# A change to a kernel

A Trainium2 kernel in Tile for eight cores. Each change is traced through the code before it is run; then its result is given, and at the end why.

## The inputs

From the reference program:

~~~python
D_MODEL = 2048
BATCH = 1
SEQ = 256
DEPTH = 2
N_MIXERS = 2
N_A = (DEPTH + 1) // 2
N_B = DEPTH // 2
EPS = 1e-6
LRU_W = D_MODEL
RG_BLOCK = 128
RG_HEADS = LRU_W // RG_BLOCK
CONV_W = 4
CONV_PAD_L = 1
CONV_PAD_R = CONV_W - 1 - CONV_PAD_L
C_RG = 8.0
NA_HEAD_DIM = 128
NA_HEADS = D_MODEL // NA_HEAD_DIM
GRID_W = 64
WIN_H = 8
WIN_W = 16
D_FF = 4 * D_MODEL
PLE_DIM = 256
kernel_name = "hybrid_rglru_natten_encoder"
_drawn_inputs = setup_float32
def setup_float32(seed: int = 0) -> dict:
    key = jax.random.key(0)
    ks = jax.random.split(key, 24)
    def nrm(k, shape, scale):
        return jax.random.normal(k, shape, jnp.float32) * scale
    x = nrm(ks[0], (BATCH, SEQ, D_MODEL), 1.0)
    p = nrm(ks[1], (DEPTH, BATCH, SEQ, PLE_DIM), 1.0)
    norm_mix = 1.0 + nrm(ks[2], (DEPTH, D_MODEL), 0.05)
    norm_mlp = 1.0 + nrm(ks[3], (DEPTH, D_MODEL), 0.05)
    norm_ple = 1.0 + nrm(ks[4], (DEPTH, D_MODEL), 0.05)
    norm_final = 1.0 + nrm(ks[5], (D_MODEL,), 0.05)
    rg_w_in = nrm(ks[6], (N_A, D_MODEL, 2 * LRU_W), D_MODEL ** -0.5)
    rg_conv_w = nrm(ks[7], (N_A, CONV_W, LRU_W), CONV_W ** -0.5)
    rg_conv_b = nrm(ks[8], (N_A, LRU_W), 0.01)
    rg_gate_a_w = nrm(ks[9], (N_A, 2, RG_HEADS, RG_BLOCK, RG_BLOCK), RG_BLOCK ** -0.5)
    rg_gate_a_b = nrm(ks[10], (N_A, 2, LRU_W), 0.01)
    rg_gate_x_w = nrm(ks[11], (N_A, 2, RG_HEADS, RG_BLOCK, RG_BLOCK), RG_BLOCK ** -0.5)
    rg_gate_x_b = nrm(ks[12], (N_A, 2, LRU_W), 0.01)
    a_c = jax.random.uniform(ks[13], (N_A, 2, LRU_W), jnp.float32, minval=0.9, maxval=0.999)
    s_lam = a_c ** (1.0 / C_RG)
    rg_lambda = jnp.log(s_lam) - jnp.log1p(-s_lam)
    rg_w_out = nrm(ks[14], (N_A, LRU_W, D_MODEL), LRU_W ** -0.5)
    na_w_qkv = nrm(ks[15], (N_B, D_MODEL, 3 * D_MODEL), D_MODEL ** -0.5)
    na_rpb = nrm(ks[16], (N_B, NA_HEADS, 2 * WIN_H - 1, 2 * WIN_W - 1), 0.1)
    na_w_out = nrm(ks[17], (N_B, D_MODEL, D_MODEL), D_MODEL ** -0.5)
    mlp_w1 = nrm(ks[18], (DEPTH, D_MODEL, D_FF), D_MODEL ** -0.5)
    mlp_w2 = nrm(ks[19], (DEPTH, D_FF, D_MODEL), D_FF ** -0.5)
    ple_w_gate = nrm(ks[20], (DEPTH, D_MODEL, D_MODEL), D_MODEL ** -0.5)
    ple_w_proj = nrm(ks[21], (DEPTH, PLE_DIM, D_MODEL), PLE_DIM ** -0.5)
    return {
        "x": x, "p": p,
        "norm_mix": norm_mix, "norm_mlp": norm_mlp, "norm_ple": norm_ple, "norm_final": norm_final,
        "rg_w_in": rg_w_in, "rg_conv_w": rg_conv_w, "rg_conv_b": rg_conv_b,
        "rg_gate_a_w": rg_gate_a_w, "rg_gate_a_b": rg_gate_a_b,
        "rg_gate_x_w": rg_gate_x_w, "rg_gate_x_b": rg_gate_x_b,
        "rg_lambda": rg_lambda, "rg_w_out": rg_w_out,
        "na_w_qkv": na_w_qkv, "na_rpb": na_rpb, "na_w_out": na_w_out,
        "mlp_w1": mlp_w1, "mlp_w2": mlp_w2,
        "ple_w_gate": ple_w_gate, "ple_w_proj": ple_w_proj,
    }
def setup_float32(seed=0):
    import zlib
    import numpy as np
    out = dict(_drawn_inputs(seed))
    spreads = {}
    factors = {'norm_ple': 7.283, 'rg_gate_a_b': 52.603, 'rg_gate_x_b': 29.653, 'na_rpb': 5.695}
    for name, (base, spread) in spreads.items():
        noise = np.random.default_rng([zlib.crc32(name.encode()), seed]).standard_normal(out[name].shape)
        drawn = base * np.exp(spread * noise) if base else spread * noise
        out[name] = __import__('jax').numpy.asarray(drawn.astype(out[name].dtype))
    for name, factor in factors.items():
        out[name] = (out[name] * factor).astype(out[name].dtype)
    return out
def setup_inputs():
    return {k: jnp.asarray(v).astype(jnp.bfloat16) for k, v in setup_float32(0).items()}
~~~

## The kernel

This version passes the check below. Parts that the changes do not touch are left out, as marked.

~~~python
import math
from contextlib import ExitStack
import numpy as np
from concourse import mybir
import concourse.bass as bass
from concourse.masks import make_identity
bf = mybir.dt.bfloat16
f32 = mybir.dt.float32
AF = mybir.ActivationFunctionType
OP = mybir.AluOpType
AX = mybir.AxisListType
ALL = ("core_a", "core_b", "hbm")
# ... lines 13 to 20 stand in the diff
        "norm_mlp": (None, ALL),
        "norm_ple": (None, ALL),
        "norm_final": (ALL,),
# ... lines 24 to 45 left out
def kernel(tc, ins, outs):
    nc = tc.nc
    V, S, P, T, Y = nc.vector, nc.scalar, nc.gpsimd, nc.tensor, nc.sync
    es = ExitStack()
    with es:
# ... lines 51 to 56 left out
        def mk(name, shape, dt=bf, tag=None, bufs=None):
            if tag is None:
                return sb.tile(shape, dt, name=name)
            return sb.tile(shape, dt, name=name, tag=tag, bufs=bufs)
        def ringtile():
            return ring.tile([128, 4096], bf, name="wt", tag="wt")
        def bank():
            return pmm.tile([128, 512], f32, name="mm", tag="mm")
        def sbank(dt=f32):
            return psm.tile([128, 512 if dt == f32 else 1024], dt, name="sm", tag="sm")
        QS = [slice(q * 64, (q + 1) * 64) for q in range(4)]
        Q2 = [slice((q % 2) * 64, (q % 2 + 1) * 64) for q in range(4)]
        HALF = [slice(0, 128), slice(128, 256)]
# ... lines 70 to 80 left out
        S.dma_start(out=gm_rows[:], in_=ins["norm_mix"][0].rearrange("(k p) -> k p", p=128))
        vecA = mk("vecA", [14, 128])
        S.dma_start(out=vecA[10:14, :], in_=ins["rg_lambda"][0].rearrange("d (k p) -> (d k) p", p=128))
        S.dma_start(out=vecA[0:8, :], in_=ins["rg_conv_w"][0].rearrange("d (k p) -> (d k) p", p=128))
        S.dma_start(out=vecA[8:10, :], in_=ins["rg_conv_b"].rearrange("d (k p) -> (d k) p", p=128))
        loads = []
        def pump(n, after=None):
            for _ in range(min(n, len(loads))):
                i = loads.pop(0)()
                if after is not None:
                    tc.add_manual_dep(i.ins, after.ins.name, mybir.DependencyInfo(mybir.DependencyClass.Sync, mybir.DependencyReason.DATA), reason="paced load")
        class Weights:
            def __init__(self, src, k, cols, width, pieces=8):
                self.t = None
                self.left = pieces
                st = k // pieces
                for i in range(pieces):
                    loads.append(lambda i=i: self.load(src, k, cols, i * st, st))
# ... lines 99 to 107 left out
        def load_cols(src, cols, pieces=8):
            return Weights(src, 16, cols, 256, pieces)
        def load_w1(l):
            return [load_cols(ins["mlp_w1"][l], slice(j * 256, (j + 1) * 256)) for j in range(4)]
# ... lines 112 to 118 left out
        for gi, nm in enumerate(("rg_gate_a_w", "rg_gate_x_w")):
            load_small(gw[:, gi], ins[nm][0].rearrange("d h i j -> i d h j"))
        wyg = load_cols(w_in, own(D), 4)
        xo = mk("xo", [128, 2, 256], bf, "xo", 1)
        load_small(xo[:], xr_[:, :, own(0)])
        vecB = mk("vecB", [12, 128])
        load_small(vecB[0:2, :], ins["norm_mix"][1, own(0)].rearrange("(k p) -> k p", p=128))
# ... lines 126 to 139 stand in the diff
        rpd = dr.tile([30, 128], bf, name="rpd")
        V.memset(rp[:], 0.0)
        load_small(maskt[:], maskd[:, :])
        load_small(rp[:, 48:79], ins["na_rpb"][0].rearrange("h r c -> (h r) c"))
        w2 = load_w2(0)
# ... lines 145 to 151 left out
        w1b = load_w1(1)
        w2b = load_w2(1)
# ... lines 154 to 156 left out
        one1 = mk("one1", [128, 1], f32)
        V.memset(one1[:], 1.0)
        warm = mk("warm", [128, 4], f32)
        S.activation(warm[:, 0:1], one1[:], AF.Exp)
        idb = mk("idb", [128, 128])
        make_identity(nc, idb[:])
        idf = mk("idf", [128, 128], f32)
        V.tensor_copy(idf[:], idb[:])
        onf = mk("onf", [128, 128], f32)
        V.memset(onf[:], 1.0)
        onb = mk("onb", [128, 256])
        V.memset(onb[:], 1.0)
        mh = mk("mh", [128, 2], f32)
# ... lines 170 to 175 left out
        for gi, nm in enumerate(("rg_gate_a_b", "rg_gate_x_b")):
            P.dma_start(out=gbz[0:1, gi], in_=ins[nm].rearrange("o d (h j) -> o d h j", h=2))
        def dummy(n, rhs=None):
            ps = sbank()
            r = wz[:] if rhs is None else rhs
            for i in range(n):
                T.matmul(ps[:, 0:r.shape[-1]], wz[:, 0:128], r, start=True, stop=True)
                r = wz[:]
# ... lines 184 to 192 stand in the diff
            s = cc.sems[sem_i[0]]
            sem_i[0] += 1
# ... lines 195 to 249 stand in the diff
            V.tensor_copy(dst, ps[:, 0:n])
        gmT = mk("gmT", [128, 16], f32)
        vA = mk("vA", [128, 14], f32)
        rows_to(gmT[:], gm_rows[:], 16)
        rows_to(vA[:], vecA[:], 14)
# ... lines 255 to 257 left out
        V.scalar_tensor_tensor(out=la_[:], in0=lam, scalar=-1.0, in1=lam, op0=OP.mult, op1=OP.min)
        S.activation(le[:], la_[:], AF.Exp)
        V.tensor_scalar(out=nl[:], in0=lam, scalar1=-1.0, scalar2=0.0, op0=OP.mult, op1=OP.max)
# ... lines 261 to 273 left out
        for q in range(4):
            for k2 in range(2):
                tp = pmm.tile([128, 1024], bf, name="mm", tag="mm")
# ... lines 277 to 287 left out
        V.tensor_tensor_reduce(out=junk[:, 1, 1536:2048], in0=xt[:, 1, 1536:2048], in1=xt[:, 1, 1536:2048], scale=1.0, scalar=0.0, op0=OP.mult, op1=OP.add, accum_out=ssq[:, 1, 3:4])
# ... lines 289 to 295 left out
        V.tensor_scalar(out=ss1[:], in0=ss0[:], scalar1=1.0 / D, scalar2=EPS, op0=OP.mult, op1=OP.add)
        P.tensor_tensor(out=r00[:], in0=ss1[:], in1=mh[:], op=OP.pow)
        dg0 = [mk("dg", [128, 128], f32, "dg", 2) for _ in range(2)]
        for hf in range(2):
            V.tensor_scalar(out=dg0[hf][:], in0=idf[:], scalar1=r00[:, hf:hf + 1], scalar2=None, op0=OP.mult)
        zps = [bank() for _ in range(2)]
# ... lines 302 to 308 stand in the diff
        zsb = [mk("zsb", [128, 256], f32, "pe", 4) for _ in range(2)]
        for c in range(2):
            V.tensor_copy(zsb[c][:], zps[c][:, 0:256])
        rsp = sbank()
        for hf in range(2):
# ... lines 314 to 321 left out
        tr, ti = [r0[:, c] for c in range(2)], [r0[:, 2 + c] for c in range(2)]
        th, av = [r1[:, c] for c in range(2)], [r1[:, 2 + c] for c in range(2)]
        gx, sq_, uu, hh = [[r2_[:, 2 * i + c] for c in range(2)] for i in range(4)]
        xc = [mk(f"xc{c}", [128, 256]) for c in range(2)]
        ygf = [mk(f"ygf{c}", [128, 256], f32) for c in range(2)]
        sqy = [mk(f"sqy{c}", [128, 256], f32, "pe", 4) for c in range(2)]
        gl = [mk(f"gl{c}", [128, 256]) for c in range(2)]
        yb = [mk(f"yb{c}", [128, 256]) for c in range(2)]
# ... lines 330 to 334 left out
        V.tensor_tensor(out=l2[:], in0=l2[:], in1=msk[:], op=OP.add)
        V.tensor_tensor(out=l2[:], in0=l2[:], in1=l3[:], op=OP.mult)
# ... lines 337 to 341 left out
        V.tensor_tensor(out=l2[:], in0=l2[:], in1=le[:], op=OP.mult)
        V.tensor_tensor(out=l2[:], in0=l2[:], in1=nl[:], op=OP.add)
        V.tensor_scalar(out=sp4[:], in0=l2[:], scalar1=4.0, scalar2=None, op0=OP.mult)
        ev = []
# ... lines 346 to 351 left out
        for c in range(2):
            for gi in range(2):
# ... lines 354 to 356 left out
                ev.append(S.activation(flat((tr, ti)[gi][c]), gp[:], AF.Tanh, scale=0.5))
            if c == 0:
                for cc_ in range(2):
                    yg_mm(cc_, 0, 4)
        for c in range(2):
# ... lines 362 to 368 stand in the diff
            yg_mm(c, 4, 16)
        V.tensor_tensor(out=tr[0], in0=av[0], in1=av[0], op=OP.mult)
        ev.append(V.scalar_tensor_tensor(out=th[0], in0=tr[0], scalar=1.0, in1=th[0], op0=OP.add, op1=OP.mult))
# ... lines 372 to 376 left out
        def gelu_out(c):
            S.activation(sqy[c][:], sqy[c][:], AF.Tanh, scale=4 * CG)
        V.tensor_tensor(out=tr[1], in0=av[1], in1=av[1], op=OP.mult)
        ev.append(V.scalar_tensor_tensor(out=th[1], in0=tr[1], scalar=1.0, in1=th[1], op0=OP.add, op1=OP.mult))
        gelu_in(0)
# ... lines 382 to 389 stand in the diff
            V.tensor_tensor_scan(out=hh[c][:, 0], data0=av[c][:, 0], data1=uu[c][:, 0], initial=0.0, op0=OP.mult, op1=OP.add)
# ... lines 391 to 418 stand in the diff
            tp = sbank(bf)
            for kk in range(2):
                for hf in range(2):
                    T.transpose(tp[:, kk * 256 + hf * 128:kk * 256 + hf * 128 + 128], pt[:, l, hf, kk * 128:(kk + 1) * 128], idb[:])
            S.activation(pT[l][:].rearrange("p a b -> p (a b)"), tp[:, 0:512], AF.Copy)
        def ple_mm(l):
            pps = bank()
            for m in range(2):
# ... lines 427 to 432 stand in the diff
                P.tensor_scalar(out=t[:, m, :], in0=h[:, m, :], scalar1=g[m], scalar2=1.0, op0=OP.mult, op1=OP.mult)
            return t
        h0g = gain("h0g", h0, gmlp[0], 256)
        h0q = [h0[:, :, QS[q]] for q in range(4)]
        h0gq = [h0g[:, :, QS[q]] for q in range(4)]
        class Mixer:
            def __init__(self, name, w, src, hq, hgq, g, dsts):
                self.__dict__.update(locals())
                self.ps = [bank() for _ in range(4)]
                self.hn = [mk(f"{name}h{q}", [128, 2, 64], f32, f"h{'b' if name == 'h1' else 'd'}{q}", 1) for q in range(4)]
                self.pl = [mk(f"{name}pl{q}", [128, 2, 64], bf, f"pl{q}", 2) for q in range(4)]
                self.st = Stat(name)
            def mm(self, c, q):
                for r in range(8):
                    for m in range(2):
# ... lines 448 to 460 stand in the diff
                self.b1 = [None] * 4
# ... lines 462 to 470 stand in the diff
                    self.b1[q] = bank()
                ps = self.b1[q]
                for jj in range(2):
                    j = 2 * j2 + jj
                    for k in range(16):
                        i = T.matmul(ps[:, j * 64:(j + 1) * 64], self.w1[j2][:, k, jj * 128:(jj + 1) * 128], self.src[q][:, k // 2, (k % 2) * 64:(k % 2 + 1) * 64], start=k == 0, stop=k == 15)
                ar = mk("ar", [128, 128], f32, "arr", 3)
# ... lines 478 to 508 stand in the diff
                for r in range(8):
                    T.matmul(self.rps[:, 0:128], idb[:], exr[q][:, r, :], start=r == 0, stop=r == 7)
            def red_ev(self, q):
# ... lines 512 to 526 stand in the diff
                self.red_ev(q)
        class Gate:
            def __init__(self, name, l, w, src, mlp, g, dsts, pl):
                self.__dict__.update(locals())
                self.h = mlp.hn
                self.ps = [None] * 4
                self.hn = [mk(f"{name}h{q}", [128, 2, 64], f32, f"hb{q}", 1) for q in range(4)]
                self.t = [None] * 4
                self.hpp = [None] * 4
                self.hppg = [None] * 4
                self.st = Stat(name)
            def prep(self, q):
                self.hpp[q] = mk("hpp", [128, 2, 64], f32, f"hpp{q}", 1)
                P.tensor_tensor(out=self.hpp[q][:], in0=self.h[q][:], in1=pp5[self.l][:, :, QS[q]], op=OP.add)
                self.hppg[q] = gain(f"hppg{q}", self.hpp[q], self.g, 64)
            def mm(self, q):
                ps = self.ps[q] = bank()
                for m in range(2):
# ... lines 545 to 553 stand in the diff
                u = mk("gu", [128, 2, 64], f32, "gu", 2)
                V.tensor_tensor(out=u[:], in0=t[:], in1=pp5g[self.l][:, :, QS[q]], op=OP.mult)
                V.tensor_tensor(out=self.pl[q], in0=u[:], in1=self.hppg[q][:], op=OP.add)
                if self.dsts is not None:
                    bcast(self.dsts[q][:], self.pl[q].rearrange("p m t -> p (m t)"))
                u2 = mk("gu2", [128, 2, 64], f32, "gu2", 2)
                V.tensor_tensor(out=u2[:], in0=t[:], in1=pp5[self.l][:, :, QS[q]], op=OP.mult)
# ... lines 561 to 569 stand in the diff
        for q in range(4):
            mx.res(q)
        pump(PACE2, i)
        Bt = mk("Bt", [128, 2, 2, 256], bf, "ptBt", 1)
        flip = mk("flip", [128, 128])
        P.memset(flip[:], 0.0)
        P.affine_select(out=flip[:], in_=flip[:], compare_op=OP.not_equal, fill=1.0, base=-127, pattern=[[1, 128]], channel_multiplier=1)
        def bias_windows(h, hf):
            rap = rpd[:]
            for rq in range(2):
                off = (h * 15 + 7 - (2 * hf + rq)) * 128
                src = bass.AP(rap.tensor, rap.offset + off, [[1, 64], [128, 4], [1, 64]])
                Y.dma_start(out=Bt[(1 - rq) * 64:(2 - rq) * 64, h, hf].rearrange("p (a b) -> p a b", a=4), in_=src)
        def bias_mask(h):
            b = Bt[:, h].rearrange("p f (r c) -> p (f r) c", c=64)
            V.tensor_tensor(out=b, in0=b, in1=maskt[:].unsqueeze(1).to_broadcast([128, 8, 64]), op=OP.add)
        def mlp_front(mlp, mx, fill):
            for j2 in range(4):
# ... lines 588 to 604 stand in the diff
            for n4 in range(4):
                i = mlp.w2g(0, n4)
                fill(16 + n4, i)
        def mlp_back(mlp, gate, fill):
# ... lines 609 to 613 left out
            gate.prep(0)
            g(1, 3)
            for n4 in range(3):
                g(2, n4)
# ... lines 618 to 655 stand in the diff
                pp5g[1] = mk("pp5g1", [128, 2, 256], f32, "gh0g", 1)
                for m in range(2):
                    P.tensor_scalar(out=pp5g[1][:, m, :], in0=pp5[1][:, m, :], scalar1=gf[m], scalar2=1.0, op0=OP.mult, op1=OP.mult)
            pump(3 if u < 16 else 2, i)
        mlp_front(ml, mx, fill0)
        pl3 = [mk(f"pl3{q}", [128, 2, 64], bf, f"pl{q}", 2) for q in range(4)]
        gt = Gate("h3", 0, wg, exq[1], ml, g3, exq[0], [p_[:] for p_ in pl3])
        mlp_back(ml, gt, fill0)
        SC = 1.0 / math.sqrt(128.0)
        qT = [mk(f"qT{hf}", [128, 2, 128]) for hf in range(2)]
        kT = mk("kT", [128, 2, 256], bf, "xo", 1)
        vT_ = [mk(f"vT{hf}", [128, 2, 128]) for hf in range(2)]
        vt = [mk(f"vt{hf}", [128, 256]) for hf in range(2)]
        qps = [None] * 4
        def qkv_mm(q, parts):
            if qps[q] is None:
                qps[q] = bank()
            for i in parts:
                w = (wq, wk, wv)[i]
                for m in range(2):
                    for k in range(16):
                        i_ = T.matmul(qps[q][:, (2 * i + m) * 64:(2 * i + m + 1) * 64], w[:, k, m * 128:(m + 1) * 128], exq[0][q][:, k // 2, (k % 2) * 64:(k % 2 + 1) * 64], start=k == 0, stop=k == 15)
# ... lines 678 to 684 stand in the diff
            V.tensor_tensor(out=vT_[hf][:, :, Q2[q]], in0=sl(2), in1=bb, op=OP.mult)
        def v_tok(hf):
            tp = sbank(bf)
# ... lines 688 to 778 stand in the diff
        for q in range(4):
            mx1.mm(1, q)
# ... lines 781 to 787 stand in the diff
            pump(3 if u < 16 else 2, i)
        mlp_front(ml1, mx1, fill1)
        pfh = [mk(f"pfh{hf}", [128, 2, 128]) for hf in range(2)]
        gt1 = Gate("h6", 1, wgb, exq[1], ml1, gf, None, [pfh[q // 2][:, :, Q2[q]] for q in range(4)])
        mlp_back(ml1, gt1, fill1)
        def final_send(name, pf, cols, n, dsts):
            tp = sbank(bf)
            for m in range(2):
                T.transpose(tp[0:n, m * 128:(m + 1) * 128], pf[:, m, cols], idb[:])
            pfT = mk(name, [n, 2, 128])
# ... lines 798 to 810 stand in the diff
            V.tensor_scalar(out=ot[:, 3:8, 1], in0=srcs[1][:, 3:8], scalar1=r[:], scalar2=None, op0=OP.mult)
            Y.dma_start(out=out_d[rows, :], in_=ot.rearrange("p r m c -> p (r m c)"))
# ... lines 813 to 836 stand in the diff
~~~

## The check

Each version is built for the chip and then run in the instruction-level simulator with its race detector on. The run must end, and the outputs must be finite and agree with the reference within bounds. A version can fail by a data race, a semaphore race, a deadlock, NaN or inf, wrong values, a read of memory that it has not written, or a refusal by the build. The simulator fills memory that was never written with NaN and refuses most reads of bytes that still belong to an earlier tile. Tile gives a tile its slot at its first write; tiles of one tag take their slots in the order in which the code first writes them, while other ready work may be reordered; a deadlock over slots is found when the kernel is built. The race detector takes semaphore waits and drains, with what follows from them, as order. Queue order serves between TensorE's matmuls and transposes, except in the row-tile case below; on another engine it does not order a compute instruction's write after an earlier compute instruction's read, whatever the distance. It also counts as data races, when nothing orders them, two engines on one PSUM bank and 32-partition quadrant, reads included; two matmuls from different row tiles of one tiling mode into one bank and quadrant; and two Pool instructions in which different Q7 cores both read or both write the same 16 partitions, the cores being counted from each operand's start partition. A wait on an engine's compute instruction covers its earlier compute instructions. Most reads of SBUF or PSUM bytes last written under another tensor's name are refused, padding included.

## Change 1, to the kernel above

~~~diff
--- before.py
+++ after.py
@@ -13,8 +13,7 @@
 D = 2048
 EPS = 1e-6
 G = [list(range(8))]
-PACE0 = (0, 0, 1, 1, 1, 1, 1, 2, 1, 2, 1, 2, 1, 1)
-PACE1 = 4
+PACE0 = (2, 1, 1, 2, 1, 1, 2, 1, 1, 2, 1, 1, 2, 1, 4)
 PACE2 = 6
 def input_shard_spec():
     return {
@@ -126,14 +125,14 @@
         load_small(vecB[2:6, :], ins["norm_mlp"].rearrange("d (k p) -> (d k) p", p=128))
         load_small(vecB[6:10, :], ins["norm_ple"].rearrange("d (k p) -> (d k) p", p=128))
         load_small(vecB[10:12, :], ins["norm_final"].rearrange("(k p) -> k p", p=128))
-        wo = load_cols(ins["rg_w_out"][0], slice(0, 256))
-        pump(len(loads))
         pt = mk("pt", [128, 2, 2, 256], bf, "ptBt", 1)
         proj = mk("proj", [128, 2, 2, 256])
-        w1 = load_w1(0)
         for l in range(2):
             load_small(pt[:, l], ins["p"][l, 0].rearrange("(t p) c -> p t c", p=128))
             load_small(proj[:, l], ins["ple_w_proj"][l].rearrange("(k p) c -> p k c", p=128))
+        wo = load_cols(ins["rg_w_out"][0], slice(0, 256))
+        pump(len(loads))
+        w1 = load_w1(0)
         maskd = nc.inline_tensor(window_mask(), name="winmask")
         maskt = mk("maskt", [128, 64], f32)
         rp = mk("rp", [30, 128])
@@ -184,9 +183,11 @@
         dummy(14)
         exq = [[mk(f"ex{s}{i}", [128, 8, 128]) for i in range(4)] for s in range(2)]
         exr = [mk(f"exr{i}", [128, 8, 128]) for i in range(4)]
-        exs = [[mk(f"exs{n}{i}", [128, 8, 1], f32) for i in range(2)] for n in range(6)]
-        exs3 = mk("exs3", [64, 8, 1], f32)
-        allb = [t for s in exq for t in s] + exr + [t for s in exs for t in s] + [exs3]
+        exs = {}
+        for nm, parts in (("h1", "B"), ("h2", "01"), ("h3", "01"), ("h4", "B"), ("h5", "0qr"), ("h6", "0qr")):
+            for c in parts:
+                exs[nm, c] = mk(f"exs{nm}{c}", [64 if c in "qr" else 128, 8, 2 if c == "B" else 1], f32)
+        allb = [t for s in exq for t in s] + exr + list(exs.values())
         cc = es.enter_context(tc.collective(replica_groups=G, shared_outs=[b[:] for b in allb], sems=56))
         sem_i = [0]
         def bcast(dst, src, pattern="R p f -> S p R f", kind="repeat"):
@@ -195,55 +196,57 @@
             inc = cc.remote_dma_broadcast_einops(dst, src, remote_sem=s, **{kind: pattern})
             cc.wait_inc(s, inc, acquire=[dst])
             return cc.last_trigger
-        def rs_from_ss(ss, name):
-            t = mk(name + "_t", [128, 1], f32)
-            V.tensor_scalar(out=t[:], in0=ss, scalar1=1.0 / D, scalar2=EPS, op0=OP.mult, op1=OP.add)
-            r = mk(name + "_r", [128, 1], f32)
-            P.tensor_tensor(out=r[:], in0=t[:], in1=mh[:, 0:1], op=OP.pow)
-            return r
-        def diag_of(r):
-            dg = mk("dg", [128, 128], f32, "dg", 2)
-            V.tensor_scalar(out=dg[:], in0=idf[:], scalar1=r[:], scalar2=None, op0=OP.mult)
-            return dg
-        def bc_mm(dg, dst, eng=None):
-            ps = sbank()
-            T.matmul(ps[:, 0:128], onf[:], dg[:], start=True, stop=True)
-            (eng or V.tensor_copy)(dst, ps[:, 0:128])
-        stat_n = [0]
         class Stat:
             def __init__(self, name):
                 self.name = name
                 self.sq = [mk("sq", [128, 2, 128], bf, f"sq{h}", 1) for h in range(2)]
-                self.dst = exs[stat_n[0]]
-                stat_n[0] += 1
-                self.r = [None, None]
-                self.dg = [None, None]
-                self.rb = [None, None]
+                self.r, self.dg, self.rb = {}, {}, {}
             def square(self, q, hq):
                 S.activation(self.sq[q // 2][:, :, Q2[q]], hq[:], AF.Square)
-            def send(self, half):
+            @staticmethod
+            def cols(part):
+                return {"B": [(0, slice(0, 128)), (1, slice(0, 128))], "0": [(0, slice(0, 128))], "1": [(1, slice(0, 128))],
+                        "q": [(1, slice(0, 64))], "r": [(1, slice(64, 128))]}[part]
+            def send(self, part):
+                cols = self.cols(part)
+                n = cols[0][1].stop - cols[0][1].start
                 ps = sbank()
-                for m in range(2):
-                    T.matmul(ps[:, 0:1], self.sq[half][:, m, :], onb[:, 0:1], start=m == 0, stop=m == 1)
-                st = mk(f"{self.name}st{half}", [128, 1], f32)
-                V.tensor_copy(st[:], ps[:, 0:1])
-                bcast(self.dst[half][:], st[:])
-            def send_q(self, q, dst):
+                for i, (half, sl) in enumerate(cols):
+                    for m in range(2):
+                        T.matmul(ps[0:n, i:i + 1], self.sq[half][:, m, sl], onb[:, 0:1], start=m == 0, stop=m == 1)
+                st = mk(f"{self.name}st{part}", [n, len(cols)], f32)
+                V.tensor_copy(st[:], ps[0:n, 0:len(cols)])
+                bcast(exs[self.name, part][:], st[:])
+            def recv(self, part, diag=True):
+                src = exs[self.name, part]
+                n, w = src.shape[0], src.shape[2]
+                ss = mk(f"{self.name}ss{part}", [n, w], f32)
+                V.reduce_sum(ss[:], src[:].rearrange("p r f -> p f r"), axis=AX.X)
+                t = mk(f"{self.name}t{part}", [n, w], f32)
+                V.tensor_scalar(out=t[:], in0=ss[:], scalar1=1.0 / D, scalar2=EPS, op0=OP.mult, op1=OP.add)
+                r = self.r[part] = mk(f"{self.name}r{part}", [n, w], f32)
+                P.tensor_tensor(out=r[:], in0=t[:], in1=mh[0:n, 0:w], op=OP.pow)
+                if diag:
+                    self.dg[part] = []
+                    for i in range(w):
+                        dg = mk("dg", [128, 128], f32, "dg", 2)
+                        V.tensor_scalar(out=dg[0:n, 0:n], in0=idf[0:n, 0:n], scalar1=r[:, i:i + 1], scalar2=None, op0=OP.mult)
+                        self.dg[part].append(dg)
+            def bc(self, part):
+                src = exs[self.name, part]
+                n, w = src.shape[0], src.shape[2]
                 ps = sbank()
-                for m in range(2):
-                    T.matmul(ps[0:64, 0:1], self.sq[1][:, m, Q2[q]], onb[:, 0:1], start=m == 0, stop=m == 1)
-                st = mk(f"{self.name}stq{q}", [64, 1], f32)
-                V.tensor_copy(st[:], ps[0:64, 0:1])
-                bcast(dst, st[:])
-            def recv(self, half, diag=True):
-                ss = mk(f"{self.name}ss{half}", [128, 1], f32)
-                V.reduce_sum(ss[:], self.dst[half][:].rearrange("p r f -> p (r f)"), axis=AX.X)
-                self.r[half] = rs_from_ss(ss[:], f"{self.name}rs{half}")
-                if diag:
-                    self.dg[half] = diag_of(self.r[half])
-            def bc(self, half):
-                self.rb[half] = mk("rb", [128, 128], f32, f"rb{half}", 2)
-                bc_mm(self.dg[half], self.rb[half][:])
+                for i in range(w):
+                    T.matmul(ps[:, i * n:(i + 1) * n], onf[0:n, :], self.dg[part][i][0:n, 0:n], start=True, stop=True)
+                rb = mk("rb", [128, n * w], f32, f"rb{part}", 1)
+                V.tensor_copy(rb[:], ps[:, 0:n * w])
+                if part in "qr":
+                    self.rb["qr".index(part) + 2] = rb[:]
+                else:
+                    b0 = 2 if part == "1" else 0
+                    for i in range(2 * w):
+                        self.rb[b0 + i] = rb[:, i * 64:(i + 1) * 64]
+                self.rb[part] = rb
         def rows_to(dst, rows, n):
             ps = sbank(bf)
             T.transpose(ps[:, 0:n], rows, idb[0:n, 0:n])
@@ -302,7 +305,6 @@
         for k in range(12):
             for c in range(2):
                 T.matmul(zps[c][:, 0:256], wxr[:, k, c * 128:(c + 1) * 128], hT[:, k, :], start=k == 0, stop=False)
-        dummy(6)
         for c in range(2):
             for k in range(12, 16):
                 T.matmul(zps[c][:, 0:256], wxr[:, k, c * 128:(c + 1) * 128], hT[:, k, :], start=False, stop=k == 15)
@@ -362,7 +364,7 @@
             for d in range(2):
                 i = d * 2 + c
                 V.tensor_scalar(out=tr[c][:, d], in0=tr[c][:, d], scalar1=sp4[:, i:i + 1], scalar2=sp4[:, i:i + 1], op0=OP.mult, op1=OP.add)
-            V.scalar_tensor_tensor(out=gx[c], in0=ti[c], scalar=1.0, in1=xc[c][:].unsqueeze(1).to_broadcast([128, 2, 256]), op0=OP.add, op1=OP.mult)
+            P.scalar_tensor_tensor(out=gx[c], in0=ti[c], scalar=1.0, in1=xc[c][:].unsqueeze(1).to_broadcast([128, 2, 256]), op0=OP.add, op1=OP.mult)
             ev.append(S.activation(flat(av[c]), flat(tr[c]), AF.Exp, scale=-1.0))
             ev.append(S.activation(flat(th[c]), flat(tr[c]), AF.Tanh))
         for c in range(2):
@@ -382,8 +384,6 @@
         gelu_in(1)
         for c in range(2):
             ev.append(S.activation(flat(sq_[c]), flat(th[c]), AF.Sqrt))
-        for c in range(2):
-            gelu_out(c)
         pieces = [[exq[1][2 * c + hf] for hf in range(2)] for c in range(2)]
         def head_tail(c):
             V.tensor_tensor(out=uu[c], in0=sq_[c], in1=gx[c], op=OP.mult)
@@ -391,28 +391,12 @@
             ev.append(V.tensor_tensor_scan(out=hh[c][:, 1, ::-1], data0=av[c][:, 1, ::-1], data1=uu[c][:, 1, ::-1], initial=0.0, op0=OP.mult, op1=OP.add))
             V.tensor_tensor(out=hh[c][:, 0], in0=hh[c][:, 0], in1=hh[c][:, 1], op=OP.add)
             V.scalar_tensor_tensor(out=gl[c][:], in0=sqy[c][:], scalar=1.0, in1=ygf[c][:], op0=OP.add, op1=OP.mult)
-            V.tensor_tensor(out=yb[c][:], in0=hh[c][:, 0], in1=gl[c][:], op=OP.mult)
+            i = V.tensor_tensor(out=yb[c][:], in0=hh[c][:, 0], in1=gl[c][:], op=OP.mult)
             for hf in range(2):
-                tr_ = bcast(pieces[c][hf][:], yb[c][:, HALF[hf]])
-            return tr_
+                bcast(pieces[c][hf][:], yb[c][:, HALF[hf]])
+            return i
         h0 = mk("h0", [128, 2, 256], f32)
         pT = [mk(f"pT{l}", [128, 2, 256]) for l in range(2)]
-        tp = sbank(bf)
-        for m in range(2):
-            for hf in range(2):
-                T.transpose(tp[:, m * 256 + hf * 128:m * 256 + hf * 128 + 128], xo[:, hf, m * 128:(m + 1) * 128], idb[:])
-        S.activation(h0[:].rearrange("p a b -> p (a b)"), tp[:, 0:512], AF.Copy)
-        trg = [head_tail(0)]
-        vB = mk("vB", [128, 12], f32)
-        rows_to(vB[:], vecB[:], 12)
-        trg.append(head_tail(1))
-        for e, n in zip(ev, PACE0):
-            pump(n, e)
-        pump(PACE1, trg[1])
-        g3 = [vB[:, i:i + 1] for i in range(2)]
-        gmlp = [[vB[:, 2 + 2 * l + m:3 + 2 * l + m] for m in range(2)] for l in range(2)]
-        gple = [[vB[:, 6 + 2 * l + m:7 + 2 * l + m] for m in range(2)] for l in range(2)]
-        gf = [vB[:, 10 + i:11 + i] for i in range(2)]
         pp5 = [mk(f"pp5{l}", [128, 2, 256], f32, f"pp{l}", 1) for l in range(2)]
         pp5g = [mk(f"pp5g0", [128, 2, 256], f32, "ppg0", 1), None]
         def ple_t(l):
@@ -427,6 +411,29 @@
                 for kk in range(2):
                     T.matmul(pps[:, m * 256:(m + 1) * 256], proj[:, l, kk, m * 128:(m + 1) * 128], pT[l][:, kk, :], start=kk == 0, stop=kk == 1)
             S.activation(pp5[l][:].rearrange("p a b -> p (a b)"), pps[:], AF.Copy, scale=0.5)
+        S.activation(warm[:, 2:3], one1[:], AF.Tanh)
+        ple_t(0)
+        gelu_out(0)
+        ple_t(1)
+        ple_mm(0)
+        ple_mm(1)
+        gelu_out(1)
+        tp = sbank(bf)
+        for m in range(2):
+            for hf in range(2):
+                T.transpose(tp[:, m * 256 + hf * 128:m * 256 + hf * 128 + 128], xo[:, hf, m * 128:(m + 1) * 128], idb[:])
+        S.activation(h0[:].rearrange("p a b -> p (a b)"), tp[:, 0:512], AF.Copy)
+        y0 = head_tail(0)
+        dummy(8, rhs=yb[0][:])
+        y1 = head_tail(1)
+        vB = mk("vB", [128, 12], f32)
+        rows_to(vB[:], vecB[:], 12)
+        for e, n in zip(ev + [y1], PACE0):
+            pump(n, e)
+        g3 = [vB[:, i:i + 1] for i in range(2)]
+        gmlp = [[vB[:, 2 + 2 * l + m:3 + 2 * l + m] for m in range(2)] for l in range(2)]
+        gple = [[vB[:, 6 + 2 * l + m:7 + 2 * l + m] for m in range(2)] for l in range(2)]
+        gf = [vB[:, 10 + i:11 + i] for i in range(2)]
         def gain(name, h, g, n):
             t = mk(name, [128, 2, n], f32, "g" + name, 1)
             for m in range(2):
@@ -448,13 +455,14 @@
                         T.matmul(self.ps[q][:, m * 64:(m + 1) * 64], self.w[:, 2 * r + c, m * 128:(m + 1) * 128], self.src[c][q // 2][:, r, Q2[q]], start=c == 0 and r == 0 and m == 0, stop=c == 1 and r == 7, skip_group_check=True)
             def out(self, q):
                 for m in range(2):
-                    V.scalar_tensor_tensor(out=self.pl[q][:, m, :], in0=self.ps[q][:, m * 64:(m + 1) * 64], scalar=self.g[m], in1=self.hgq[q][:, m, :], op0=OP.mult, op1=OP.add)
-                return bcast(self.dsts[q][:], self.pl[q][:].rearrange("p m t -> p (m t)"))
+                    i = V.scalar_tensor_tensor(out=self.pl[q][:, m, :], in0=self.ps[q][:, m * 64:(m + 1) * 64], scalar=self.g[m], in1=self.hgq[q][:, m, :], op0=OP.mult, op1=OP.add)
+                bcast(self.dsts[q][:], self.pl[q][:].rearrange("p m t -> p (m t)"))
+                return i
             def res(self, q):
                 V.tensor_tensor(out=self.hn[q][:], in0=self.ps[q][:, 0:128].rearrange("p (m t) -> p m t", m=2), in1=self.hq[q], op=OP.add)
                 self.st.square(q, self.hn[q])
         class Mlp:
-            def __init__(self, name, w1, w2, src, h, st, gcol, dsts):
+            def __init__(self, name, w1, w2, src, h, st, gcol, dsts, res_first):
                 self.__dict__.update(locals())
                 self.aT = [mk("aT", [128, 8, 64], bf, f"aT{q}", 1) for q in range(4)]
                 self.rp = None
@@ -462,9 +470,6 @@
                 self.hn = [mk(f"{name}h{q}", [128, 2, 64], f32, f"hc{q}", 1) for q in range(4)]
                 self.pl = [mk(f"{name}pl{q}", [128, 2, 64], bf, f"pl{q}", 2) for q in range(4)]
                 self.hg = [None] * 4
-                self.r2 = [None] * 2
-                self.r2g = [None] * 2
-                self.bk = [[None, None] for _ in range(4)]
                 self.so = Stat(name)
             def w1u(self, j2, q):
                 if j2 == 0:
@@ -478,31 +483,30 @@
                 S.activation(ar[:], ps[:, j2 * 128:(j2 + 1) * 128], AF.Relu)
                 V.tensor_tensor(out=self.aT[q][:, 2 * j2:2 * j2 + 2, :].rearrange("p a b -> p (a b)"), in0=ar[:], in1=ar[:], op=OP.mult)
                 return i
-            def gains(self, half):
-                rb = self.st.rb[half]
-                r2 = mk("r2", [128, 128], f32, f"r2{half}", 1)
+            def gains(self):
+                rb = self.st.rb["B"]
+                r2 = mk("r2", [128, 256], f32, "r2", 1)
                 P.tensor_tensor(out=r2[:], in0=rb[:], in1=rb[:], op=OP.mult)
-                self.r2[half] = r2
-                t = mk("r2g", [128, 2, 128], f32, f"r2g{half}", 1)
+                self.r2 = r2
+                t = mk("r2g", [128, 2, 256], f32, "r2g", 1)
                 for m in range(2):
                     P.tensor_scalar(out=t[:, m, :], in0=r2[:], scalar1=self.gcol[m], scalar2=1.0, op0=OP.mult, op1=OP.mult)
-                self.r2g[half] = t
+                self.r2g = t
             def hgains(self, q):
                 self.hg[q] = gain(f"hg{q}", self.h[q], self.gcol, 64)
             def w2g(self, q, n4):
-                b, hi = n4 // 2, (n4 % 2) * 256
-                if n4 % 2 == 0:
-                    self.bk[q][b] = bank()
-                ps = self.bk[q][b]
+                ps = bank()
                 for nn in range(4):
                     for j in range(8):
-                        i = T.matmul(ps[:, hi + nn * 64:hi + (nn + 1) * 64], self.w2[n4][:, j, nn * 128:(nn + 1) * 128], self.aT[q][:, j, :], start=j == 0, stop=j == 7)
+                        i = T.matmul(ps[:, nn * 64:(nn + 1) * 64], self.w2[n4][:, j, nn * 128:(nn + 1) * 128], self.aT[q][:, j, :], start=j == 0, stop=j == 7)
                 o = self.rp[q // 2][:, q % 2]
-                if n4 == 1:
-                    V.tensor_copy(o[:, 0:512], ps[:])
+                d = o[:, n4 * 256:(n4 + 1) * 256]
+                if n4 % 2 == 0:
+                    V.tensor_copy(d, ps[:, 0:256])
+                else:
+                    S.activation(d, ps[:, 0:256], AF.Copy)
                 if n4 == 3:
-                    S.activation(o[:, 512:1024], ps[:], AF.Copy)
-                    return bcast(exr[q][:], o.rearrange("p (s f) -> p s f", s=8), "R p S f -> S p R f", kind="rearrange")
+                    bcast(exr[q][:], o.rearrange("p (s f) -> p s f", s=8), "R p S f -> S p R f", kind="rearrange")
                 return i
             def red_mm(self, q):
                 self.rps = sbank()
@@ -512,15 +516,15 @@
                 ps = self.rps[:, 0:128].rearrange("p (m t) -> p m t", m=2)
                 def payload():
                     t1 = mk("t1", [128, 2, 64], f32, "t1", 2)
-                    V.tensor_tensor(out=t1[:], in0=ps, in1=self.r2g[q // 2][:, :, Q2[q]], op=OP.mult)
+                    V.tensor_tensor(out=t1[:], in0=ps, in1=self.r2g[:, :, QS[q]], op=OP.mult)
                     V.tensor_tensor(out=self.pl[q][:], in0=t1[:], in1=self.hg[q][:], op=OP.add)
                     bcast(self.dsts[q][:], self.pl[q][:].rearrange("p m t -> p (m t)"))
                 def residual():
                     t2 = mk("t2", [128, 2, 64], f32, "t2", 2)
-                    V.tensor_tensor(out=t2[:], in0=ps, in1=self.r2[q // 2][:, Q2[q]].unsqueeze(1).to_broadcast([128, 2, 64]), op=OP.mult)
+                    V.tensor_tensor(out=t2[:], in0=ps, in1=self.r2[:, QS[q]].unsqueeze(1).to_broadcast([128, 2, 64]), op=OP.mult)
                     V.tensor_tensor(out=self.hn[q][:], in0=t2[:], in1=self.h[q][:], op=OP.add)
                     self.so.square(q, self.hn[q])
-                for f in (residual, payload) if q == 3 else (payload, residual):
+                for f in (residual, payload) if q in self.res_first else (payload, residual):
                     f()
             def red(self, q):
                 self.red_mm(q)
@@ -545,9 +549,9 @@
                     for k in range(16):
                         T.matmul(ps[:, m * 64:(m + 1) * 64], self.w[:, k, m * 128:(m + 1) * 128], self.src[q][:, k // 2, (k % 2) * 64:(k % 2 + 1) * 64], start=k == 0, stop=k == 15)
             def ev_a(self, q):
-                rb = self.mlp.so.rb[q // 2]
+                rb = self.mlp.so.rb[q]
                 self.t[q] = mk("gt", [128, 2, 64], f32, "gt", 2)
-                V.tensor_tensor(out=self.t[q][:], in0=self.ps[q][:, 0:128].rearrange("p (m t) -> p m t", m=2), in1=rb[:, Q2[q]].unsqueeze(1).to_broadcast([128, 2, 64]), op=OP.mult)
+                V.tensor_tensor(out=self.t[q][:], in0=self.ps[q][:, 0:128].rearrange("p (m t) -> p m t", m=2), in1=rb.unsqueeze(1).to_broadcast([128, 2, 64]), op=OP.mult)
                 S.activation(self.t[q][:], self.t[q][:], AF.Tanh, scale=0.5)
             def ev_b(self, q):
                 t = self.t[q]
@@ -561,9 +565,10 @@
                 V.tensor_tensor(out=self.hn[q][:], in0=u2[:], in1=self.hpp[q][:], op=OP.add)
                 self.st.square(q, self.hn[q])
         mx = Mixer("h1", wo, pieces, h0q, h0gq, gmlp[0], exq[0])
-        dummy(20, rhs=hh[0][:, 0])
         for q in range(4):
             mx.mm(0, q)
+            if q % 2 == 0:
+                pump(2, y1)
         for q in range(4):
             mx.mm(1, q)
             i = mx.out(q)
@@ -588,17 +593,13 @@
                 for q in range(4):
                     i = mlp.w1u(j2, q)
                     u = j2 * 4 + q
-                    if u == 1:
-                        mx.st.send(0)
-                    elif u == 3:
-                        mx.st.send(1)
-                    elif u == 7:
-                        for half in range(2):
-                            mx.st.recv(half)
+                    if u == 2:
+                        mx.st.send("B")
+                    elif u == 6:
+                        mx.st.recv("B")
                     elif u == 9:
-                        for half in range(2):
-                            mx.st.bc(half)
-                            mlp.gains(half)
+                        mx.st.bc("B")
+                        mlp.gains()
                         for qq in range(4):
                             mlp.hgains(qq)
                     fill(u, i)
@@ -618,38 +619,28 @@
             mlp.red(1)
             gate.prep(1)
             gate.mm(0)
+            mlp.so.send("0")
             g(2, 3)
-            mlp.so.send(0)
+            mlp.so.recv("0")
             g(3, 0)
-            mlp.so.recv(0)
             g(3, 1)
+            mlp.so.bc("0")
+            gate.ev_a(0)
+            gate.ev_b(0)
             g(3, 2)
-            mlp.so.bc(0)
-            mlp.red_mm(2)
-            gate.ev_a(0)
-            mlp.red_ev(2)
-            gate.ev_b(0)
-            if gate.l == 0:
-                gate.mm(1)
+            mlp.red(2)
+            gate.prep(2)
+            gate.mm(1)
+            if gate.l == 1:
+                mlp.so.send("q")
             g(3, 3)
-            if gate.l == 1:
-                gate.mm(1)
-                gate.mm(2)
             gate.ev_a(1)
             gate.ev_b(1)
-            gate.prep(2)
-        ml = Mlp("h2", w1, w2, exq[0], mx.hn, mx.st, gple[0], exq[1])
+        ml = Mlp("h2", w1, w2, exq[0], mx.hn, mx.st, gple[0], exq[1], (1, 3))
         t = mk("rp0", [128, 4096], bf, "big", 1)[:].rearrange("p (q f) -> p q f", q=4)
         ml.rp = [t[:, 0:2], t[:, 2:4]]
         def fill0(u, i):
-            if u == 8:
-                ple_t(0)
-                ple_t(1)
-            elif u == 10:
-                ple_mm(0)
-            elif u == 11:
-                ple_mm(1)
-            elif u == 13:
+            if u == 13:
                 for m in range(2):
                     P.tensor_scalar(out=pp5g[0][:, m, :], in0=pp5[0][:, m, :], scalar1=g3[m], scalar2=1.0, op0=OP.mult, op1=OP.mult)
             elif u == 14:
@@ -678,7 +669,7 @@
                 pump(2, i_)
         def qkv_ev(q):
             hf = q // 2
-            bb = gt.st.rb[hf][:, Q2[q]].unsqueeze(1).to_broadcast([128, 2, 64])
+            bb = gt.st.rb[q].unsqueeze(1).to_broadcast([128, 2, 64])
             sl = lambda i: qps[q][:, 2 * i * 64:2 * (i + 1) * 64].rearrange("p (m t) -> p m t", m=2)
             V.scalar_tensor_tensor(out=qT[hf][:, :, Q2[q]], in0=sl(0), scalar=SC, in1=bb, op0=OP.mult, op1=OP.mult)
             V.tensor_tensor(out=kT[:, :, QS[q]], in0=sl(1), in1=bb, op=OP.mult)
@@ -688,91 +679,84 @@
             for m in range(2):
                 T.transpose(tp[:, m * 128:(m + 1) * 128], vT_[hf][:, m, :], idb[:])
             S.activation(vt[hf][:], tp[:, 0:256], AF.Copy)
-        qkv_mm(0, (0, 1, 2))
+        qkv_mm(0, (0, 1))
+        gt.st.send("0")
         ml.red(3)
         gt.prep(3)
         gt.mm(2)
-        gt.st.send(0)
-        ml.so.send(1)
-        qkv_mm(1, (0, 1))
-        ml.so.recv(1)
-        ml.so.bc(1)
+        ml.so.send("1")
+        qkv_mm(0, (2,))
+        qkv_mm(1, (0,))
+        gt.st.recv("0")
+        ml.so.recv("1")
         gt.mm(3)
+        ml.so.bc("1")
         gt.ev_a(2)
-        qkv_mm(1, (2,))
         gt.ev_a(3)
         gt.ev_b(2)
         gt.ev_b(3)
-        gt.st.recv(0)
-        gt.st.bc(0)
+        qkv_mm(1, (1, 2))
+        gt.st.bc("0")
+        qkv_ev(0)
+        qkv_ev(1)
         for h in range(2):
             for hf in range(2):
                 bias_windows(h, hf)
-        qkv_mm(2, (0,))
-        gt.st.send(1)
-        qkv_mm(2, (1, 2))
-        qkv_ev(0)
-        qkv_ev(1)
+        qkv_mm(2, (0, 1))
+        gt.st.send("1")
+        qkv_mm(2, (2,))
         v_tok(0)
         bias_mask(0)
         bias_mask(1)
         h3g = [gain(f"h3g{q}", gt.hn[q], gmlp[1], 64) for q in range(4)]
-        qkv_mm(3, (0, 1, 2))
-        gt.st.recv(1)
-        gt.st.bc(1)
+        gt.st.recv("1")
+        qkv_mm(3, (0, 1))
+        gt.st.bc("1")
         qkv_ev(2)
+        qkv_mm(3, (2,))
         qkv_ev(3)
-        units = [(h, hf) for h in range(2) for hf in range(2)]
-        ob = [mk(f"ob{h}{hf}", [128, 128]) for h, hf in units]
+        ob = [mk(f"ob{h}", [128, 256]) for h in range(2)]
         opieces = [[exq[1][2 * h + hf] for hf in range(2)] for h in range(2)]
-        sps, pn, den = {}, {}, {}
-        def at_score(u):
-            h, hf = u
-            sps[u] = bank()
-            T.matmul(sps[u][:, 0:256], flip[:], Bt[:, h, hf, :], start=True, stop=False)
-            T.matmul(sps[u][:, 0:256], qT[hf][:, h, :], kT[:, h, :], start=False, stop=True)
-        def at_soft(u):
-            nmx = mk("nmx", [128, 1], f32, "nmx", 4)
-            V.reduce_max(nmx[:], sps[u][:, 0:256], axis=AX.X, negate=True)
-            pe = mk("pe", [128, 256], f32, "pe", 4)
-            den[u] = mk("den", [128, 1], f32, "den", 4)
-            S.activation(pe[:], sps[u][:, 0:256], AF.Exp, bias=nmx[:], accum_out=den[u][:])
-            pn[u] = pe
-        def at_norm(u):
-            V.reciprocal(den[u][:], den[u][:])
-            p_ = mk("pn", [128, 256], bf, "pn", 4)
-            V.tensor_scalar(out=p_[:], in0=pn[u][:], scalar1=den[u][:], scalar2=None, op0=OP.mult)
-            pn[u] = p_
-        def at_out(u, i):
-            h, hf = u
-            tp = sbank(bf)
-            for kh in range(2):
-                T.transpose(tp[:, kh * 128:(kh + 1) * 128], pn[u][:, kh * 128:(kh + 1) * 128], idb[:])
-            PT = mk("PT", [128, 256], bf, "PT", 2)
-            S.activation(PT[:], tp[:, 0:256], AF.Copy)
+        sps, pe, den, tps, pts = {}, {}, {}, {}, {}
+        def at_score(h):
+            sps[h] = bank()
+            for hf in range(2):
+                T.matmul(sps[h][:, hf * 256:(hf + 1) * 256], flip[:], Bt[:, h, hf, :], start=True, stop=False)
+                T.matmul(sps[h][:, hf * 256:(hf + 1) * 256], qT[hf][:, h, :], kT[:, h, :], start=False, stop=True)
+        def at_soft(h):
+            nmx = mk(f"nmx{h}", [128, 2], f32)
+            V.reduce_max(nmx[:], sps[h][:].rearrange("p (a k) -> p a k", a=2), axis=AX.X, negate=True)
+            den[h] = mk(f"den{h}", [128, 2], f32)
+            pe[h] = [mk("pe", [128, 256], f32, "pe", 4) for _ in range(2)]
+            for hf in range(2):
+                S.activation(pe[h][hf][:], sps[h][:, hf * 256:(hf + 1) * 256], AF.Exp, bias=nmx[:, hf:hf + 1], accum_out=den[h][:, hf:hf + 1])
+        def at_norm(h):
+            V.reciprocal(den[h][:], den[h][:])
+            pn = [mk("pn", [128, 256], bf, "pn", 4) for _ in range(2)]
+            tps[h] = sbank(bf)
+            for hf in range(2):
+                V.tensor_scalar(out=pn[hf][:], in0=pe[h][hf][:], scalar1=den[h][:, hf:hf + 1], scalar2=None, op0=OP.mult)
+                for kh in range(2):
+                    T.transpose(tps[h][:, kh * 256 + hf * 128:kh * 256 + hf * 128 + 128], pn[hf][:, kh * 128:(kh + 1) * 128], idb[:])
+        def at_out(h):
+            pts[h] = mk(f"PT{h}", [128, 512])
+            S.activation(pts[h][:], tps[h][:, 0:512], AF.Copy)
             ops = bank()
             for kh in range(2):
-                T.matmul(ops[:, 0:128], vt[kh][:, h * 128:(h + 1) * 128], PT[:, kh * 128:(kh + 1) * 128], start=kh == 0, stop=kh == 1)
-            V.tensor_copy(ob[i][:], ops[:, 0:128])
-            bcast(opieces[h][hf][:], ob[i][:])
-        for u in units[:2]:
-            at_score(u)
-        for u in units[:2]:
-            at_soft(u)
+                T.matmul(ops[:, 0:256], vt[kh][:, h * 128:(h + 1) * 128], pts[h][:, kh * 256:(kh + 1) * 256], start=kh == 0, stop=kh == 1)
+            V.tensor_copy(ob[h][:], ops[:, 0:256])
+            for hf in range(2):
+                bcast(opieces[h][hf][:], ob[h][:, HALF[hf]])
+        at_score(0)
+        at_score(1)
+        at_soft(0)
         v_tok(1)
-        for u in units[2:]:
-            at_score(u)
-        at_norm(units[0])
-        at_soft(units[2])
-        at_norm(units[1])
-        at_out(units[0], 0)
-        at_soft(units[3])
-        at_norm(units[2])
-        at_out(units[1], 1)
-        at_norm(units[3])
-        at_out(units[2], 2)
-        at_out(units[3], 3)
-        dummy(14)
+        at_norm(0)
+        at_soft(1)
+        at_out(0)
+        at_norm(1)
+        at_out(1)
+        dummy(4, rhs=ob[1][:])
         mx1 = Mixer("h4", wno, opieces, [h_[:] for h_ in gt.hn], [h_[:] for h_ in h3g], gmlp[1], exq[0])
         for q in range(4):
             mx1.mm(0, q)
@@ -781,7 +765,7 @@
             mx1.out(q)
         for q in range(4):
             mx1.res(q)
-        ml1 = Mlp("h5", w1b, w2b, exq[0], mx1.hn, mx1.st, gple[1], exq[1])
+        ml1 = Mlp("h5", w1b, w2b, exq[0], mx1.hn, mx1.st, gple[1], exq[1], (1, 2, 3))
         t = mk("rp1", [128, 4096], bf, "big", 1)[:].rearrange("p (q f) -> p q f", q=4)
         ml1.rp = [t[:, 0:2], t[:, 2:4]]
         def fill1(u, i):
@@ -798,13 +782,9 @@
             V.tensor_copy(pfT[:].rearrange("p m c -> p (m c)"), tp[0:n, 0:256])
             for m in range(2):
                 bcast(dsts[m], pfT[:, m, :])
-        def final_out(name, st, n, srcs, rows):
-            ss = mk(name + "ss", [n, 1], f32)
-            V.reduce_sum(ss[:], st.rearrange("p r f -> p (r f)"), axis=AX.X)
-            t = mk(name + "t", [n, 1], f32)
-            V.tensor_scalar(out=t[:], in0=ss[:], scalar1=1.0 / D, scalar2=EPS, op0=OP.mult, op1=OP.add)
-            r = mk(name + "r", [n, 1], f32)
-            P.tensor_tensor(out=r[:], in0=t[:], in1=mh[0:n, 0:1], op=OP.pow)
+        def final_out(part, n, srcs, rows):
+            gt1.st.recv(part, diag=False)
+            r = gt1.st.r[part]
             ot = ringtile()[0:n, 0:2048].rearrange("p (r m c) -> p r m c", r=8, m=2)
             V.tensor_scalar(out=ot[:, :, 0], in0=srcs[0], scalar1=r[:], scalar2=None, op0=OP.mult)
             S.activation(ot[:, 0:3, 1], srcs[1][:, 0:3], AF.Copy, scale=r[:])
@@ -813,24 +793,27 @@
         finA = [exq[0][0][:], exq[0][1][:]]
         finC = [exq[0][2][0:64], exq[0][3][0:64]]
         finD = [exr[0][0:64], exr[1][0:64]]
-        stA, stC, stD = gt1.st.dst[0][:], gt1.st.dst[1][0:64], exs3[:]
-        ml1.red_mm(3)
-        ml1.red_ev(3)
-        ml1.so.send(1)
+        gt1.mm(2)
         final_send("pfA", pfh[0], slice(0, 128), 128, finA)
-        gt1.st.send(0)
+        gt1.st.send("0")
+        ml1.so.recv("q")
+        dummy(6)
+        ml1.so.bc("q")
+        ml1.red(3)
+        gt1.ev_a(2)
+        ml1.so.send("r")
+        gt1.ev_b(2)
         gt1.prep(3)
-        ml1.so.recv(1)
+        dummy(4)
+        final_send("pfC", pfh[1], Q2[2], 64, finC)
+        gt1.st.send("q")
         gt1.mm(3)
-        ml1.so.bc(1)
-        gt1.ev_a(2)
+        ml1.so.recv("r")
+        ml1.so.bc("r")
         gt1.ev_a(3)
         gt1.ev_b(3)
         final_send("pfD", pfh[1], Q2[3], 64, finD)
-        gt1.st.send_q(3, stD)
-        gt1.ev_b(2)
-        final_send("pfC", pfh[1], Q2[2], 64, finC)
-        gt1.st.send_q(2, stC)
-        final_out("fA", stA, 128, finA, HALF[0])
-        final_out("fD", stD, 64, finD, QS[3])
-        final_out("fC", stC, 64, finC, QS[2])
+        gt1.st.send("r")
+        final_out("0", 128, finA, HALF[0])
+        final_out("q", 64, finC, QS[2])
+        final_out("r", 64, finD, QS[3])
~~~

### Trace

1. Hunks, in the diff's order.
- Pacing: `PACE0` goes from 14 to 15 entries, `PACE1` goes.
- Loads: `pt`/`proj` move before `wo`, `w1` after `pump(len(loads))`.
- `exs` becomes a dict of parts ("B" [128,8,2]; "0","1" [128,8,1]; "q","r" [64,8,1]).
- `Stat` is rewritten: send/recv/bc per part; tags `rbB`, `rb0`, `rb1`, `rbq`, `rbr`, `dg`.
- `gx` moves to Pool. A dummy goes. `ple_t`/`ple_mm` move ahead of `head_tail`, which now returns a Vector instruction.
- `Mixer.out` returns a Vector instruction; Mlp gets one [128,256] `r2`, one `r2g`, one bank per `w2g`, and `res_first`.
- Gate reads `rb[q]`. The schedules of `mlp_back`, qkv and the tail change. Attention works per head.

2. Pacing. `ev` gets 4 Tanh (c, gi), 4 Exp/Tanh, 2 from `th`, 2 Sqrt and 2 scans = 14 in printed lines; with `y1`, 15, the length of `PACE0`. The sum is 23, then `pump(2, y1)` at q=0 and q=2 gives 27, then 6 gives 33. The old figures were 15+4+6 = 25. The w1 pieces are 4*8 = 32, so they are all traced before `mlp_front`, earlier than before. Could a load wait on something that waits on it? `y1` depends on scans, `gl` and `yb`, and no paced weight feeds those. Later tiles reuse ring slots in order of use. The ring's depth is in lines left out; no printed line makes a cycle.

3. Does each pumped `after` have `.ins`? `y1` and `out` now give Vector instructions, `w2g` a matmul as `w1u` already does. Yes.

4. `pt` and `proj` must be loaded before `ple_t(0)`: the full pump after `wo` empties the list, so both are in. `Bt` shares `ptBt` with one slot; it is first written by `bias_windows` after `ple_t(1)` has read `pt`. `pp5` is written before `fill0` at u==13 and `prep(0)` read it.

5. Semaphores: 56. Bcasts: heads 4; mixers 8; stats 1+2+2+1+3+3 = 12; `w2g` 4+4; payloads 4+4; h3 gate 4; attention 4; final 6. That is 54, each with its own index. The old count was 55. Fits.

6. Are exs keys met? Names are h1 "B", h2 and h3 "01", h4 "B", h5 and h6 "0qr". Layer 0 sends h2 "0","1", h3 "0","1"; layer 1 sends h5 "0" and "q" in `mlp_back`, "r" in the tail; h6 "0","q","r". All keys exist, each sent once, all in `allb`. No statistic destination is reused, so no earlier reader exists.

7. `send("B")`: columns i=0 and 1 of one bank. Group 0 runs m=0 start, m=1 stop; then group 1's start clears the bank's bits. The Trainium skill's PSUM page says bits are cleared, not data, and group 0 is closed, so column 0 stays. The Vector copy reads [128,2] after both. For "r", `sl` = 64:128 of the stationary's free dimension, output partitions 0:64. Good.

8. `recv`: the rearranged view is [n,w,8], reduced to [n,w]; `mh[0:n, 0:w]` is within [128,2]; dg[0:64,0:64] is written and exactly that is read. `dg` has two slots: "B" takes both; `gt.st.recv("0")` and `ml.so.recv("1")` hold one each, freed by bc("1") and bc("0"), with no third between. No cycle.

9. `bc`: for "q" the matmul is K=64, out ps[:,0:64], the only one in its bank, so no second row tile meets it. Keys: "B" sets 0..3, "0" sets 0,1, "1" sets 2,3, "q" 2, "r" 3. `ev_a(2)` in layer 1 reads rb[2], set by `bc("q")` before it; `ev_a(3)` follows `bc("r")`. In layer 0 both follow `bc("1")`.

10. Single-slot rb tags: h2's `rb0` is last read by `ev_a(1)`, before `gt.st.bc("0")` writes h3's; `rb1` by `ev_a(3)` before `gt.st.bc("1")`; h5's `rb0` comes after `qkv_ev(1)`. In order.

11. `sq` tags, one slot each. h2's sq0 is written in red(0), red(1), read by `mlp.so.send("0")`, and h3 first writes sq0 in `ev_b(0)`, later. In the tail, h5's sq1 columns 64:128 come from `ml1.red(3)`, `send("r")` reads them, and only then `gt1.ev_b(2)` writes h6's sq1. Had `send("r")` followed `gt1.st.send("q")`, which reads h6's sq1, the slot could have deadlocked; it does not. `send("q")` in `mlp_back` reads columns 0:64, all from red(2).

12. Tail producers: `gt1.prep(2)` is in `mlp_back`, `prep(3)` after `red(3)`, `mm(2)` after payload 2. finA overwrites exq[0][0..1], last read by `w1u`; finC goes to exq[0][2..3], finD to exr[0..1], whose readers `red_mm(0)`/`red_mm(1)` came long before. Row ranges: "q" is paired with finC and QS[2], "r" with finD and QS[3]. Right.

13. Banks held across the qkv stretch: qps0, ps2, qps1, ps3 = 4, a number that Mixer already needs; qps2 comes after `qkv_ev(0)`. `w2g` banks are each read at once. qkv groups split by `gt.mm(2)` are closed groups, so nothing is cleared half-way.

14. Attention. `at_score` opens hf=0, closes it, then hf=1: same reasoning as step 7. `reduce_max` covers both halves, so ACT reads after all PE writes. `tps[h]` uses columns kh*256+hf*128, to 512 of 1024. The copied block kh is keys by 256 queries, so `ops[:,0:256]` is right. `at_score` needs qT[1], done by `qkv_ev(3)`; `v_tok(1)` precedes `at_out(0)`. The "pe" tag has 4 slots; zsb and sqy are finished. "pn" makes 4 of 4.

15. `dummy(8, rhs=yb[0][:])`: yb is bf16, written by `head_tail(0)`. The dtype of `wz` is in lines left out; a clash would refuse. `r2_`, indexed to 8 pieces of 512, does not settle it.

16. `P.scalar_tensor_tensor` for `gx`: all operands start at partition 0. in0 and in1 lie in SBUF (`ti` from ACT's output, `xc` made by `mk`), so the Pool rule against PSUM is kept. The scalar is immediate and the operators are add and mult. Is the instruction there on Pool? The Trainium skill does not say; its GPSIMD page names tensor_tensor and other operations without excluding this. Pool's shared port with Vector costs time, not order; Tile supplies the waits to `uu`.

17. Space: PT +1 KiB, rb +0.5 KiB, the rest near zero; the total cannot be formed.

18. Weighing: no ordering, slot or index fault was found. What stays open is a refusal of the Pool instruction or of space (H), then a slot cycle in the ring (D). The riskiest new access is h6's sq1 against `ml1.so.send("r")`, closed by that send standing before `gt1.ev_b(2)`. The forecast is a pass.

Verdict before the run: it passes the check (chance of passing: 77 in 100).

### Result

The version was refused by the build.

~~~text
ValueError: I-453: Engine Pool is invalid for TensorScalarPtr instruction. Must be DVE. A scalar_tensor_tensor runs only on the Vector engine (DVE), and the compiler refuses the program. Use nc.vector.scalar_tensor_tensor
~~~

## Trying a fix

Step 16 of the trace already raised this: it asked whether the instruction exists on Pool and left it open. The message answers for `P.scalar_tensor_tensor` writing `gx[c]`: I-453 says that engine Pool is invalid and must be DVE. No other printed line issues it from `P`.

~~~diff
--- before.py
+++ after.py
@@ -365,5 +365,5 @@
                 i = d * 2 + c
                 V.tensor_scalar(out=tr[c][:, d], in0=tr[c][:, d], scalar1=sp4[:, i:i + 1], scalar2=sp4[:, i:i + 1], op0=OP.mult, op1=OP.add)
-            P.scalar_tensor_tensor(out=gx[c], in0=ti[c], scalar=1.0, in1=xc[c][:].unsqueeze(1).to_broadcast([128, 2, 256]), op0=OP.add, op1=OP.mult)
+            V.scalar_tensor_tensor(out=gx[c], in0=ti[c], scalar=1.0, in1=xc[c][:].unsqueeze(1).to_broadcast([128, 2, 256]), op0=OP.add, op1=OP.mult)
             ev.append(S.activation(flat(av[c]), flat(tr[c]), AF.Exp, scale=-1.0))
             ev.append(S.activation(flat(th[c]), flat(tr[c]), AF.Tanh))
~~~

The line returns to the Vector form that the passing version built, with the same operands, so I-453 has no source left in the printed code. The patch adds no tile, semaphore or bank. The refusal may have hidden a later fault: the SBUF total, the ring order of the paced loads, or a slot cycle over `dg`, `sq` or the banks in the rewritten schedules. Most counts in the trace close, so a pass is likelier than not. Chance of passing: 72 in 100.

The patched version passed the check.

The run confirms that the Vector form builds and that the rest of the diff, left as it was, passes with it in one run, which tested no hunk alone; it was not run on a chip. The patch cures the fault and gives up the move of `gx` to Pool. The same line could instead be mended with `P.tensor_scalar` and `P.tensor_tensor`, a form that no run here tested.

## Why change 1 failed

The rule that decides the case is one of opcode and engine, and it comes from the build's refusal: the fused instruction exists on Vector alone, whatever its operands, shapes and operators. The build yielded no program, so that run tested nothing else in the diff. Before the change, the same call with the same operands stood on `V`, and that alone protected it.

The trace in hindsight. Step 16 went wrong by leaving its own question without an answer. The checks it made before that question, of memory, partitions and operators, do not decide whether an opcode exists on an engine. The printed code gives a warning but no rule: every other printed `scalar_tensor_tensor` is called on `V`, while Pool gets `tensor_tensor`, `tensor_scalar`, `memset`, `affine_select` and DMA. Step 18 ranked this refusal first among the open risks, yet forecast a pass.

Step 5 recounts correctly: 4+8+12+8+8+4+4+6 is 54. Its old figure, 55, recounts too, since the statistics were 13 then.

Step 2 left a slot cycle in the ring open, step 15 the dtype of `wz` and step 17 the space. The patched version keeps those lines and passed, so none of the three stopped it. No second fault showed.

To carry over. When a change moves an instruction to another engine, check that the opcode itself exists there, apart from its operands; a `scalar_tensor_tensor` belongs to Vector only, and on Pool it has to be split into operations such as `tensor_tensor`.
